# A change to a kernel

A Trainium2 kernel in raw Bass. Each change is traced through the code before it is run; then its result is given, and at the end why.

## The inputs

From the reference program:

~~~python
D_MODEL = 1024
BATCH = 1
SEQ = 1024
DEPTH = 1
HEAD_DIM = 64
N_HEADS = D_MODEL // HEAD_DIM
N_HEADS_SB = N_HEADS // 2
N_HEADS_DIL = N_HEADS - N_HEADS_SB
D_SB = N_HEADS_SB * HEAD_DIM
D_DIL = N_HEADS_DIL * HEAD_DIM
D_IN = 3 * D_SB + 3 * D_DIL
D_FF = 2816
DILATED_PATTERNS = ((128, 1), (512, 4), (2048, 16))
BLOCK = 128
ROPE_THETA = 10000.0
RMS_EPS = 1e-6
HALF_STEP = 0.5
kernel_name = 'hybrid_stickbreak_dilated_macaron'
_drawn_inputs = setup_inputs
def setup_inputs(seed: int = 0) -> dict:
    key = jax.random.key(seed)
    ks = jax.random.split(key, 16)
    def normal(k, shape, scale):
        return jax.random.normal(k, shape, jnp.float32) * scale
    def gain(k, shape):
        return 1.0 + 0.02 * jax.random.normal(k, shape, jnp.float32)
    dm, df = D_MODEL ** -0.5, D_FF ** -0.5
    return {
        'x': normal(ks[0], (BATCH, SEQ, D_MODEL), 1.0),
        'ffn1_norm': gain(ks[1], (DEPTH, D_MODEL)),
        'ffn1_w_gate': normal(ks[2], (DEPTH, D_MODEL, D_FF), dm),
        'ffn1_w_up': normal(ks[3], (DEPTH, D_MODEL, D_FF), dm),
        'ffn1_w_down': normal(ks[4], (DEPTH, D_FF, D_MODEL), df),
        'mix_norm': gain(ks[5], (DEPTH, D_MODEL)),
        'w_in': normal(ks[6], (DEPTH, D_MODEL, D_IN), dm),
        'sb_out_norm': gain(ks[7], (DEPTH, D_SB)),
        'dil_out_norm': gain(ks[8], (DEPTH, D_DIL)),
        'w_out': normal(ks[9], (DEPTH, D_MODEL, D_MODEL), dm),
        'ffn2_norm': gain(ks[10], (DEPTH, D_MODEL)),
        'ffn2_w_gate': normal(ks[11], (DEPTH, D_MODEL, D_FF), dm),
        'ffn2_w_up': normal(ks[12], (DEPTH, D_MODEL, D_FF), dm),
        'ffn2_w_down': normal(ks[13], (DEPTH, D_FF, D_MODEL), df),
        'final_norm': gain(ks[14], (D_MODEL,)),
    }
def setup_inputs(seed=0):
    import zlib
    import numpy as np
    out = dict(_drawn_inputs(seed))
    spreads = {}
    factors = {'ffn1_norm': 5.052,
     'sb_out_norm': 5.703,
     'dil_out_norm': 5.956,
     'ffn2_norm': 8.0,
     'final_norm': 2.873}
    for name, (base, spread) in spreads.items():
        noise = np.random.default_rng([zlib.crc32(name.encode()), seed]).standard_normal(out[name].shape)
        drawn = base * np.exp(spread * noise) if base else spread * noise
        out[name] = jnp.asarray(drawn.astype(out[name].dtype))
    for name, factor in factors.items():
        out[name] = (out[name] * factor).astype(out[name].dtype)
    return out
~~~

## The kernel

This version passes the check below. Parts that the changes do not touch are left out, as marked.

~~~python
from contextlib import ExitStack
import numpy as np
import concourse.bass as bass
from concourse import mybir
F32 = mybir.dt.float32
F32R = mybir.dt.float32r
ALU = mybir.AluOpType
ACT = mybir.ActivationFunctionType
P = 128
SEQ = 1024
D = 1024
DFF = 2816
HEAD = 64
HALF = 512
TT = SEQ // P
KT = D // P
CH = 2
PAIRS = 4
GROUP = D // 2
EPS = 1e-6
SCALE = HEAD ** -0.5
NEG = -1e30
class Norm:
# ... lines 24 to 32 stand in the diff
            self.lo = sem(f"{tag}_lo_split")
    def row_root(self, act, x, t, squares):
        b = self.b
# ... lines 36 to 39 left out
        act.wait_ge(self.square_root, 2 * t + 1)
        act.activation(b.root[:, t:t + 1], b.sumsq[:, t:t + 1], ACT.Sqrt, scale=1.0 / D,
                       bias=b.eps[:, 0:1]).then_inc(self.square_root, 1)
# ... lines 43 to 62 stand in the diff
                if i == 3:
                    last.then_inc(self.turned, 1)
    def hi_part(self, act, r, bank):
        half, f = r // 2, 4 * (r % 2)
        for j in range(4):
            act.wait_ge(self.turned, 4 * r + j + 1)
            act.activation(self.xn_hi[:, f + j, half * HALF:(half + 1) * HALF], self.b.ps[:, bank + j, :], ACT.Copy,
                           scale=self.gain[:, f + j:f + j + 1]).then_inc(self.hi, 1)
    def lo_part(self, dve, r, bank):
        half, f = r // 2, 4 * (r % 2)
        for j in range(4):
            cols = slice(half * HALF, (half + 1) * HALF)
            dve.wait_ge(self.hi, 4 * r + j + 1)
            dve.scalar_tensor_tensor(out=self.xn_lo[:, f + j, cols], in0=self.b.ps[:, bank + j, :],
                                     scalar=self.gain[:, f + j:f + j + 1],
                                     in1=self.xn_hi[:, f + j, cols].bitcast(F32),
                                     op0=ALU.mult, op1=ALU.subtract).then_inc(self.lo, 1)
def address(eng, value):
    return value if isinstance(value, int) else eng.snap(value)
NP = DFF // (2 * P)
A11, A12, S1, S2, S3, A22, S4 = range(7)
KINDS = 7
PRODUCTS_A = 2 * KINDS
PRODUCTS_ALL = PRODUCTS_A * NP
# ... lines 87 to 93 left out
DOWN = ((H11, "w00", 0, True, (0, 0)), (H21, "w10", 4, True, (0, 0)), (HS2, T2_AT, 0, False, (0, 1)),
# ... lines 95 to 99 left out
def ffn_block(nc, b, sem, tag, weights, norm, next_norm, t, scratch, x_src, store, load_x=False, next_weights=None,
              final_gain=None):
    with ExitStack() as ctx:
        w_gate, w_up, w_down = weights
        h_dram, t_dram = scratch
        first_hi, first_lo = b.first_pair
        raw = (b.w_raw, t.up_raw)
# ... lines 107 to 111 left out
        x_hi = [x_part(first_hi, t.xr_hi, kind) for kind in range(KINDS)]
        x_lo = [x_part(first_lo, t.xr_lo, kind) for kind in range(KINDS)]
        x_raw = [t.work[:, i * 2048:(i + 1) * 2048].rearrange("p (k c) -> p k c", c=HALF) for i in range(4)]
        rows = t.work[:, :].rearrange("p (t d) -> p t d", d=D)
# ... lines 116 to 127 left out
        def b_raw(m):
            i = m % SLOTS_B
            if i < 4:
                return raw[i // 2][:, i % 2, :, :].rearrange("p k c -> p (k c)")
            return t.down_raw[:, i - 4, :]
        def b_op(hi, m):
            i = m % SLOTS_B
            return (t.xr_hi if hi else t.xr_lo)[:, i // 2, 2 * (i % 2):2 * (i % 2) + 2, :]
# ... lines 136 to 144 stand in the diff
        silu_done, h_done, h_sum = sem(f"{tag}_silu_done"), sem(f"{tag}_h_done"), sem(f"{tag}_h_sum")
        h_stored = [[sem(f"{tag}_h_stored{part}{i}") for i in range(2)] for part in range(2)]
# ... lines 147 to 151 left out
        stored = sem(f"{tag}_stored")
        if next_weights is not None:
            next_loaded = [sem(f"{tag}_next_w_loaded{i}") for i in range(CH)]
# ... lines 155 to 167 stand in the diff
            def store_h(c, part):
                if part == 0:
# ... lines 170 to 178 left out
            def load_op(m):
                h, w, _, _, _ = DOWN[m // NP]
# ... lines 181 to 183 left out
                elif i < 4:
                    sp.wait_ge(w_split, PRODUCTS_ALL - 4 + i // 2 + 1)
# ... lines 186 to 190 left out
                if w in ("w00", "w10", "w11"):
                    tile, col = int(w[1]), int(w[2])
                    src = w_down[(2 * c + tile) * P:(2 * c + tile + 1) * P, col * HALF:(col + 1) * HALF]
                else:
                    sp.wait_ge(down_moved, 32 * NP)
                    src = t_dram[c, :, w[0], w[1], :]
                sp.dma_start(b_raw(m)[:, HALF:D], src).then_inc(op_loaded[i], 16)
            if load_x:
                for r in range(4):
                    sp.dma_start(rows[:, r, :], x_src[r * P:(r + 1) * P, :]).then_inc(row_loaded[r], 16)
# ... lines 201 to 210 stand in the diff
            load_down(0)
            for c in range(NP):
                if c > 0:
                    store_h(c - 1, 1)
                if c < NP - 1:
                    for mt in range(2):
                        sp.wait_ge(w_split, PRODUCTS_A * c + 2 * A22 + mt + 1)
# ... lines 218 to 243 left out
            if next_weights is not None:
                for i in range(CH):
                    sp.wait_ge(op_split, STEPS_B - 4 + i)
                    sp.dma_start(b.w_raw[:, i, :, :], next_weights[i * P:(i + 1) * P, :].rearrange(
                        "p (k f) -> p k f", k=KT)).then_inc(next_loaded[i], 16)
            for r in range(TT):
                if final_gain is not None:
# ... lines 251 to 253 left out
                sp.dma_start(store[r * P:(r + 1) * P, :], rows[:, r, :]).then_inc(stored, 16)
            if final_gain is not None:
                sp.wait_ge(stored, 16 * TT)
            else:
# ... lines 258 to 277 stand in the diff
            def h_sums(c):
                h = h_buf[c % 2]
# ... lines 280 to 282 left out
                pool.tensor_tensor(h[:, HS1, :], h[:, H12, :], h[:, H22, :], ALU.add).then_inc(h_sum, 1)
                pool.wait_ge(h_sum, 4 * c + 1)
                pool.tensor_tensor(h[:, HS3, :], h[:, H12, :], h[:, H11, :], ALU.subtract).then_inc(h_sum, 1)
                pool.tensor_tensor(h[:, HS2, :], h[:, HS1, :], h[:, H11, :], ALU.subtract).then_inc(h_sum, 1)
                pool.wait_ge(h_sum, 4 * c + 3)
                pool.tensor_tensor(h[:, HS4, :], h[:, H21, :], h[:, HS2, :], ALU.subtract).then_inc(h_sum, 1)
            def down_sums(c):
# ... lines 290 to 292 left out
                pool.tensor_tensor(blk(T1_AT), blk((0, 1)), blk((0, 0)), ALU.subtract).then_inc(t_sum, 1)
                pool.wait_ge(t_sum, 4 * c + 1)
                pool.tensor_tensor(blk(T3_AT), blk((0, 1)), blk((1, 1)), ALU.subtract).then_inc(t_sum, 1)
                pool.wait_ge(t_sum, 4 * c + 2)
                pool.tensor_tensor(blk(T2_AT), blk((1, 1)), blk(T1_AT), ALU.subtract).then_inc(t_sum, 1)
                pool.wait_ge(t_sum, 4 * c + 3)
                pool.tensor_tensor(blk(T4_AT), blk((1, 0)), blk(T2_AT), ALU.subtract).then_inc(t_sum, 1)
# ... lines 300 to 306 left out
        def _(act):
            def weight_hi(n):
                c, kind, mt = n // PRODUCTS_A, n % PRODUCTS_A // 2, n % 2
# ... lines 310 to 316 stand in the diff
            def copy_out(c, p, to, n_done):
                mt = p % 2
# ... lines 319 to 321 left out
                act.activation(keep[:, to[mt], :], b.ps[:, mt, :], ACT.Copy).then_inc(copied, 1)
            def silu(c, at, n_added):
                act.wait_ge(added, 6 * c + n_added)
                act.activation(keep[:, at, :], keep[:, at, :], ACT.Silu).then_inc(silu_done, 1)
            def behind(c, p):
# ... lines 327 to 336 left out
                if p == 10:
# ... lines 338 to 340 left out
                    act.activation(keep[:, silu_out, :], b.ps[:, 0, :], ACT.Silu).then_inc(silu_done, 1)
                if p == 13:
                    silu(c, copied2[0], 5)
            def op_hi(m):
                act.wait_ge(op_loaded[m % SLOTS_B], 32 * (m // SLOTS_B + 1))
                if m < SLOTS_B:
                    act.wait_ge(product, PRODUCTS_ALL - PRODUCTS_A + 2 * (m // 2) + 2)
                else:
# ... lines 349 to 368 stand in the diff
                        act.wait_ge(row_loaded[min(r, 4)], 16)
# ... lines 370 to 402 stand in the diff
            for m in range(SLOTS_B, STEPS_B):
                op_hi(m)
                r = m - (6 * NP + AHEAD)
                if 0 <= r < 4:
                    act.wait_ge(y_added, 4 * 5 + r + 1)
                    next_norm.row_root(act, rows, r, next_squares)
            if next_weights is not None:
                for i in range(CH):
                    act.wait_ge(next_loaded[i], 16)
                    act.activation(b.w_hi[i][:, :, :], b.w_raw[:, i, :, :], ACT.Copy).then_inc(op_hi_done, 1)
# ... lines 413 to 418 left out
        def _(dve):
            def weight_lo(n):
                kind, mt = n % PRODUCTS_A // 2, n % 2
                dve.wait_ge(w_hi_done, n + 1)
                dve.tensor_tensor(ring(False, n % RING), a_raw(kind, mt), ring(True, n % RING).bitcast(F32),
                                  ALU.subtract).then_inc(w_split, 1)
            def add(c, p, at, bank):
# ... lines 426 to 457 left out
            def op_lo(m):
                dve.wait_ge(op_hi_done, m + 1)
                dve.tensor_tensor(b_op(False, m), b_raw(m).rearrange("p (o c) -> p o c", c=HALF),
                                  b_op(True, m).bitcast(F32), ALU.subtract).then_inc(op_split, 1)
            def add_down(i):
                half, cols = DOWN[i][4]
                for j in range(4):
                    r = 4 * half + j
                    dve.wait_ge(step_done, 4 * (NP * (i + 1) - 1) + j + 1)
                    dve.wait_ge(back_loaded, 32)
# ... lines 468 to 477 stand in the diff
                dve.scalar_tensor_tensor(out=rows[:, r, :], in0=rows[:, r, :], scalar=b.rstd[:, r:r + 1],
                                         in1=t.s_raw[:, :, :].rearrange("p a c -> p (a c)"), op0=ALU.mult,
                                         op1=ALU.mult).then_inc(normed, 1)
            def finished(r):
                if final_gain is not None:
                    normed_result(r)
                else:
                    next_norm.row_scale(dve, rows, r)
            if load_x:
                dve.memset(b.eps[:, :], EPS).then_inc(b.eps_set, 1)
            for r in range(4):
                norm.row_scale(dve, rows, r)
            if load_x:
# ... lines 491 to 533 stand in the diff
                    op_lo(m)
            for m in range(SLOTS_B, STEPS_B):
# ... lines 536 to 539 left out
                if 0 <= r < 4:
                    if final_gain is not None and r == 0:
                        dve.wait_ge(gain_loaded, 16)
                    finished(r)
            if next_weights is not None:
                for i in range(CH):
                    dve.wait_ge(op_hi_done, STEPS_B + i + 1)
                    dve.tensor_tensor(b.w_lo[i][:, :, :], b.w_raw[:, i, :, :], b.w_hi[i][:, :, :].bitcast(F32),
                                      ALU.subtract)
                next_norm.lo_part(dve, 0, 4)
                next_norm.lo_part(dve, 1, 4)
            add_down(6)
            for r in range(4, TT):
# ... lines 553 to 577 stand in the diff
                    pe.wait_ge(added, 6 * (c - 1) + 1 + mt)
                if kind == 2 and c > 0:
                    pe.wait_ge(added, 6 * (c - 1) + 5 + mt)
                if kind in (3, 4, 5):
                    pe.wait_ge(copied, 6 * c + 2 * (kind - 3) + 1 + mt)
                if kind == 6:
                    pe.wait_ge(added, 6 * c + 3 + mt)
# ... lines 585 to 590 stand in the diff
                    last = pe.matmul(out, lo[:, k, :], x_hi[kind][:, k, :], start=False, stop=(k == KT // 2 - 1),
                                     skip_group_check=True)
                last.then_inc(product, 1)
            def down(m):
                i, c = m // NP, m % NP
                _, _, bank, opens, _ = DOWN[i]
                hi, lo = b_op(True, m), b_op(False, m)
                pe.wait_ge(op_split, m + 1)
                for j in range(4):
                    if c == 0 and i >= 2:
                        pe.wait_ge(y_added, 4 * (i - 2) + j + 1)
                    out, tok = b.ps[:, bank + j, :], slice(j * P, (j + 1) * P)
# ... lines 603 to 605 left out
                    last = pe.matmul(out, lo[:, 0, tok], hi[:, 1, :], start=False, stop=(c == NP - 1),
                                     skip_group_check=True)
# ... lines 608 to 620 stand in the diff
            for m in range(STEPS_B):
                if m == NP:
                    pe.wait_ge(added, 6 * NP)
                down(m)
                if next_weights is not None and m == 6 * NP + 6:
                    pe.wait_ge(y_added, 4 * 6)
                    next_norm.turn(pe, 0, 4)
# ... lines 628 to 662 left out
def values_done(it, kind, s, j):
    bank = banks_back(it, kind, s, j, 2)
# ... lines 665 to 674 left out
def heads_block(nc, b, sem, norm, w_in, mask, log_count, cos, sin, o_dram, w_out, group_gain):
    with ExitStack() as ctx:
        def sb(name, shape, dt=F32):
            return ctx.enter_context(nc.sbuf_tensor(f"heads_{name}", shape, dt))
# ... lines 679 to 709 left out
        turned, turn_hi_done, turn_split = sem("turned"), sem("turn_hi_done"), sem("turn_split")
# ... lines 711 to 716 left out
        BANK_PV, BANK_TURN, BANK_PROJ = 4, 5, 7
# ... lines 718 to 733 left out
        def _(sp):
            def load_weights(it, kind, piece):
                n = 3 * kind + piece
                slot = n % 2
                first = address(sp, (6 * it + n) * P)
                sp.wait_ge(w_split, 2 + 6 * it + n - 1)
                sp.dma_start(w_raw[slot][:, :, :], w_in[bass.ds(first, P), :].rearrange(
                    "p (k c) -> p k c", k=KT)).then_inc(w_loaded[slot], 16)
            def load_out_weights(f):
                sp.dma_start(b.w_raw[:, f % 2, :, :], w_out[f * P:(f + 1) * P, :].rearrange(
                    "p (k c) -> p k c", k=KT)).then_inc(out_w_loaded[f % 2], 16)
            def swap_halves(it, kind, j):
                sp.wait_ge(proj_free, 1 + HALVES * run(it, kind) + j + 1)
                for head in range(2):
                    for part in range(2):
                        src = head * HEAD + part * 32
# ... lines 750 to 752 left out
            def store_part(it, kind, part):
                cols = slice(part * HALF, (part + 1) * HALF)
                sp.wait_ge(o_copied, 1 + STEPS * run(it, kind) + 4 * part + 4)
                for head in range(2):
                    first = address(sp, kind * GROUP + it * P + head * HEAD)
# ... lines 758 to 789 left out
            sp.wait_ge(b.x_stored, 16 * TT)
            for dst, src in ((mask_f[:, :, :], mask), (log_count_sb[:, :], log_count), (cos_sb[:, :], cos),
                             (sin_sb[:, :], sin)):
                sp.dma_start(dst, src).then_inc(tables_loaded, 16)
# ... lines 794 to 805 left out
        def _(pool):
# ... lines 807 to 813 left out
            def split_weights(it, kind, piece):
# ... lines 815 to 817 left out
                pool.tensor_tensor(w_lo[slot][:, :, :], w_raw[slot][:, :, :], w_hi[slot][:, :, :].bitcast(F32),
                                   ALU.subtract).then_inc(w_split, 1)
            def rotate_cos(it, j):
# ... lines 821 to 824 left out
                pool.tensor_tensor(rot_out[:, :], qk_raw[j % 2][:, :], cos_sb[:, half * HALF:(half + 1) * HALF],
                                   ALU.mult).then_inc(rot_cos, 1)
            def projected_lo(it, j):
# ... lines 828 to 830 left out
                pool.tensor_tensor(qk_lo[SB_KIND][piece][:, cols], qk_raw[j % 2][:, :],
                                   qk_hi[SB_KIND][piece][:, cols].bitcast(F32), ALU.subtract).then_inc(sb_split, 1)
# ... lines 833 to 850 left out
            def split_out_weights(f):
                raw = b.w_raw[:, f % 2, :, :].rearrange("p k c -> p (k c)")
# ... lines 853 to 878 left out
        def _(act):
# ... lines 880 to 908 left out
            def weights_hi(it, kind, s, j, v_turn):
                n = 1 + TURNS * run(it, kind) + turn_index(s, j, v_turn)
                bank = BANK_TURN + turn_index(s, j, v_turn) % 2
# ... lines 912 to 937 left out
            def split_out_weights(f):
# ... lines 939 to 941 left out
                act.activation(norm.xn_hi[:, f, :], b.w_raw[:, f % 2, :, :].rearrange("p k c -> p (k c)"), ACT.Copy,
                               scale=group_gain[:, f:f + 1]).then_inc(out_w_hi_done, 1)
# ... lines 944 to 1010 left out
        def _(dve):
# ... lines 1012 to 1029 left out
            def normalize(it, s, a):
# ... lines 1031 to 1037 left out
                dve.tensor_scalar(weight[s % 2][a][:, keys], weight[s % 2][a][:, keys], row_inv[:, c:c + 1], None,
                                  ALU.mult).then_inc(dil_weights, 1)
# ... lines 1040 to 1044 left out
            def weights_lo(it, kind, s, j, v_turn):
                n = 1 + TURNS * run(it, kind) + turn_index(s, j, v_turn)
                bank = BANK_TURN + turn_index(s, j, v_turn) % 2
# ... lines 1048 to 1070 left out
            def rotate(it, j):
# ... lines 1072 to 1075 left out
                dve.tensor_tensor(rot_swap[j % 2][:, :], rot_swap[j % 2][:, :], sin_sb[:, cols], ALU.mult).then_inc(rot_sin, 1)
                dve.wait_ge(rot_sin, n + 1)
                dve.wait_ge(rot_cos, n + 1)
                dve.tensor_tensor(rot_out[:, :], rot_out[:, :], rot_swap[j % 2][:, :], ALU.add).then_inc(rot_sum, 1)
# ... lines 1080 to 1141 left out
        def _(pe):
# ... lines 1143 to 1194 left out
            def turn_weights(it, kind, s, j, v_turn):
# ... lines 1196 to 1203 left out
                last.then_inc(turned, 1)
            def turn_v(it, kind, half, bank, before):
# ... lines 1206 to 1211 left out
                last.then_inc(turned, 1)
# ... lines 1213 to 1220 left out
            def values_behind(it, kind, s, j, n):
                bank = banks_back(it, kind, s, j, n)
                if bank:
                    it0, kind0, s0, _ = bank
# ... lines 1225 to 1253 left out
            for j in range(HALVES):
                if j == 2:
                    pe.wait_ge(norm.lo, 16)
# ... lines 1257 to 1279 left out
OQ = 256
def output_block(nc, b, sem, w_split_buffers, o_split_buffers, o_dram, x_dram):
    with ExitStack() as ctx:
        def sb(name, shape, dt=F32):
            return ctx.enter_context(nc.sbuf_tensor(f"out_{name}", shape, dt))
        (w_hi, w_lo), (o_hi, o_lo) = w_split_buffers, o_split_buffers
        o_raw = [b.scaled[:, i, :].rearrange("p (f c) -> p f c", c=OQ) for i in range(4)]
        o_sq = sb("o_sq", [P, KT, OQ])
        ones = sb("ones", [P, 1])
        root, rstd = sb("root", [P, 2 * TT]), sb("rstd", [P, 2 * TT])
# ... lines 1290 to 1296 stand in the diff
        QUARTERS = SEQ // OQ
        BANK_SUM = (7, 4, 5, 6)
        SUMS_BEHIND = {1: 0, 3: 1, 9: 2, 15: 3}
        def features(group):
            return slice(group * (KT // 2), (group + 1) * (KT // 2))
        COLS = 2 * OQ // P
        @block.sync
        def _(sp):
# ... lines 1305 to 1323 left out
            for t in range(TT):
                sp.wait_ge(y_added, 4 * t + 4)
                sp.dma_start(x_dram[t * P:(t + 1) * P, :], b.x[:, t, :]).then_inc(stored, 16)
            b.x_stored = stored
        @block.gpsimd
        def _(pool):
            for n in range(2 * QUARTERS):
# ... lines 1331 to 1338 stand in the diff
        def _(act):
            def quarter(q):
                for group in range(2):
                    n = 2 * q + group
                    act.wait_ge(o_loaded[n % 4], 16 * (q // 2 + 1))
                    act.activation(o_hi[:, features(group), q * OQ:(q + 1) * OQ], o_raw[n % 4], ACT.Copy
                                   ).then_inc(o_hi_done, 1)
                for group in range(2):
# ... lines 1347 to 1349 left out
                    act.activation(o_sq[:, features(group), :], o_raw[n % 4], ACT.Square).then_inc(o_squared, 1)
            def roots(q):
                act.wait_ge(sums_ready, q + 1)
                act.activation(root[:, q * COLS:(q + 1) * COLS], b.ps[:, BANK_SUM[q], 0:COLS], ACT.Sqrt,
                               scale=1.0 / GROUP, bias=b.eps[:, 0:1]).then_inc(root_done, 1)
# ... lines 1355 to 1364 left out
        def _(dve):
# ... lines 1366 to 1373 left out
            def reciprocals(q):
                cols = slice(q * COLS, (q + 1) * COLS)
                dve.wait_ge(root_done, q + 1)
                dve.reciprocal(rstd[:, cols], root[:, cols]).then_inc(rstd_done, 1)
# ... lines 1378 to 1381 left out
            for t in range(TT):
# ... lines 1383 to 1391 left out
                for half in range(2):
                    cols = slice(half * HALF, (half + 1) * HALF)
                    for group in range(2):
# ... lines 1395 to 1398 left out
                        dve.scalar_tensor_tensor(out=b.x[:, t, cols], in0=b.ps[:, m % 3, :],
                                                 scalar=rstd[:, 2 * t + group:2 * t + group + 1],
                                                 in1=b.x[:, t, cols], op0=ALU.mult, op1=ALU.add
                                                 ).then_inc(y_added, 1)
# ... lines 1403 to 1409 stand in the diff
                        last = pe.matmul(b.ps[:, BANK_SUM[q], c:c + 1],
                                         o_sq[:, group * (KT // 2), tt * P:(tt + 1) * P], ones[:, :],
# ... lines 1412 to 1414 left out
            for t in range(TT):
# ... lines 1416 to 1436 left out
    def __init__(self, sb, work=None):
# ... lines 1438 to 1443 left out
def constants():
    half = HEAD // 2
# ... lines 1446 to 1450 left out
    ident = np.eye(P, dtype=np.float32)
# ... lines 1452 to 1460 left out
def build(nc, a, out):
    x_dram = nc.dram_tensor("x_between", [SEQ, D], F32, kind="Internal").ap()
    o_dram = nc.dram_tensor("o_between", [D, SEQ], F32, kind="Internal").ap()
    with ExitStack() as ctx:
        def sem(name):
            return ctx.enter_context(nc.semaphore(name))
        def sb(name, shape, dt=F32):
            return ctx.enter_context(nc.sbuf_tensor(name, shape, dt))
        b = Buffers()
# ... lines 1470 to 1475 stand in the diff
        b.w_hi = [sb(f"w_hi{t}", [P, KT, P], F32R) for t in range(CH)]
        b.w_lo = [sb(f"w_lo{t}", [P, KT, P], F32R) for t in range(CH)]
        b.first_pair = [sb(f"first_{n}", [P, KT, SEQ], F32R) for n in ("hi", "lo")]
        b.constants_loaded, b.eps_set = sem("constants_loaded"), sem("eps_set")
        b.constants = [(b.ident[:, :], a["ident_c"])] + [
# ... lines 1481 to 1493 left out
        with nc.sbuf_tensor("x_second", [P, TT * D], F32) as work:
# ... lines 1495 to 1533 left out
~~~

## The check

Each version is built for the chip and then run in the instruction-level simulator with its race detector on. The run must end, and the outputs must be finite and agree with the reference within bounds. A version can fail by a data race, a semaphore race, a deadlock, NaN or inf, wrong values, a read of memory that it has not written, or a refusal by the build. The simulator fills memory that was never written with NaN and refuses most reads of bytes that still belong to an earlier tile.

## Change 1, to the kernel above

~~~diff
--- before.py
+++ after.py
@@ -24,9 +24,8 @@
     def __init__(self, sem, tag, b, gain, xn_hi, xn_lo):
         self.b, self.gain, self.xn_hi, self.xn_lo = b, gain, xn_hi, xn_lo
         self.square_root = sem(f"{tag}_sum_of_squares_and_root")
-        self.rstd = sem(f"{tag}_rstd")
+        self.rows = sem(f"{tag}_rstd_and_scaled_rows")
         if gain is not None:
-            self.scaled = sem(f"{tag}_scaled")
             self.turned = sem(f"{tag}_turned")
         if xn_hi is not None:
             self.hi = sem(f"{tag}_hi_split")
@@ -43,20 +42,20 @@
     def row_reciprocal(self, dve, t):
         b = self.b
         dve.wait_ge(self.square_root, 2 * t + 2)
-        dve.reciprocal(b.rstd[:, t:t + 1], b.root[:, t:t + 1]).then_inc(self.rstd, 1)
-        dve.wait_ge(self.rstd, t + 1)
+        dve.reciprocal(b.rstd[:, t:t + 1], b.root[:, t:t + 1]).then_inc(self.rows, 1)
+        dve.wait_ge(self.rows, t + 1 if self.gain is None else 2 * t + 1)
     def row_scale(self, dve, x, t):
         self.row_reciprocal(dve, t)
         if t >= 4:
             dve.wait_ge(self.turned, 8)
         dve.tensor_scalar(self.b.scaled[:, t % 4, :], x[:, t, :], self.b.rstd[:, t:t + 1], None, ALU.mult
-                          ).then_inc(self.scaled, 1)
+                          ).then_inc(self.rows, 1)
     def turn(self, pe, r, bank, read=0):
         b, half, f = self.b, r // 2, 4 * (r % 2)
         if read:
             pe.wait_ge(self.lo, read)
         for i in range(4):
-            pe.wait_ge(self.scaled, 4 * half + i + 1)
+            pe.wait_ge(self.rows, 2 * (4 * half + i + 1))
             for j in range(4):
                 last = pe.transpose(b.ps[:, bank + j, i * P:(i + 1) * P],
                                     b.scaled[:, i, (f + j) * P:(f + j + 1) * P], b.ident[:, :])
@@ -136,9 +135,9 @@
         squares = [first_hi[:, 6 + i, :] for i in range(2)]
         next_squares = [t.wr_hi[:, 2 * i:2 * i + 2, :].rearrange("p a c -> p (a c)") for i in range(2)]
         row_loaded = [sem(f"{tag}_row_loaded{i}") for i in range(5)] if load_x else None
-        gate_up_loaded = [sem(f"{tag}_{n}_loaded") for n in ("gate", "up")]
+        gate_up_loaded = [[sem(f"{tag}_{n}_loaded{tile}") for tile in range(2)] for n in ("gate", "up")]
         down_moved = sem(f"{tag}_down_loaded_and_sums_stored")
-        raw_copied, raw_copied21, x_sum = sem(f"{tag}_x_raw"), sem(f"{tag}_x_raw21"), sem(f"{tag}_x_sum")
+        raw_copied, raw_joined, x_sum = sem(f"{tag}_x_raw_copied"), sem(f"{tag}_x_raw_joined"), sem(f"{tag}_x_sum")
         x_hi_done, x_split = sem(f"{tag}_x_hi_done"), sem(f"{tag}_x_split")
         w_sum, w_hi_done, w_split = sem(f"{tag}_w_sum"), sem(f"{tag}_w_hi_done"), sem(f"{tag}_w_split")
         product, copied, added = sem(f"{tag}_product"), sem(f"{tag}_copied"), sem(f"{tag}_added")
@@ -155,13 +154,22 @@
         if final_gain is not None:
             gain_loaded, normed = sem(f"{tag}_final_gain"), sem(f"{tag}_normed")
         block = ctx.enter_context(nc.Block())
-        TURNS_X = ((0, 0, 0), (0, 4, 4), (1, 4, 4), (1, 0, 4))
+        X_PIECES = 16
+        def x_piece(kind, j):
+            return 4 * kind + j + 1 if kind < 4 else X_PIECES + kind - 3
+        BANK_X = {(0, j): 4 + j for j in range(4)}
+        BANK_X.update({(1, 0): 2, (1, 1): 3, (1, 2): 6, (1, 3): 7})
+        BANK_X.update({(2, j): 4 + j for j in range(4)})
+        BANK_X.update({(3, j): 6 + j % 2 for j in range(4)})
         @block.sync
         def _(sp):
+            def load_tile(mt, c, tile):
+                w = (w_gate, w_up)[mt]
+                sp.dma_start(raw[mt][:, tile, :, :], w[(2 * c + tile) * P:(2 * c + tile + 1) * P, :].rearrange(
+                    "p (k f) -> p k f", k=KT)).then_inc(gate_up_loaded[mt][tile], 16)
             def load_columns(mt, c):
-                w = (w_gate, w_up)[mt]
-                sp.dma_start(raw[mt][:, :, :, :], w[2 * c * P:2 * (c + 1) * P, :].rearrange(
-                    "(t p) (k f) -> p t k f", p=P, k=KT)).then_inc(gate_up_loaded[mt], 16)
+                for tile in range(2):
+                    load_tile(mt, c, tile)
             def load_down(c):
                 sp.dma_start(t.down_raw[:, :, :], w_down[2 * c * P:2 * (c + 1) * P, :].rearrange(
                     "(t p) d -> p t d", p=P)).then_inc(down_moved, 16)
@@ -201,10 +209,12 @@
                     if r == 0:
                         for dst, src in b.constants:
                             sp.dma_start(dst, src).then_inc(b.constants_loaded, 16)
-                load_columns(0, 0)
-                load_columns(1, 0)
+                load_tile(0, 0, 0)
+                load_tile(1, 0, 0)
                 sp.dma_start(rows[:, 4:TT, :], x_src[HALF:SEQ, :].rearrange("(t p) d -> p t d", p=P)
                              ).then_inc(row_loaded[4], 16)
+                load_tile(0, 0, 1)
+                load_tile(1, 0, 1)
             else:
                 load_columns(0, 0)
                 load_columns(1, 0)
@@ -258,20 +268,32 @@
                 b.x_stored = stored
         @block.gpsimd
         def _(pool):
+            def join_x(kind):
+                for j in range(4):
+                    pool.wait_ge(x_split, x_piece(kind, j))
+                    pool.tensor_tensor(x_raw[kind][:, j, :], x_hi[kind][:, j, :].bitcast(F32),
+                                       x_lo[kind][:, j, :].bitcast(F32), ALU.add).then_inc(raw_joined, 1)
             def weight_sums(c):
                 for mt in range(2):
-                    pool.wait_ge(gate_up_loaded[mt], 16 * (c + 1))
+                    pool.wait_ge(gate_up_loaded[mt][1], 16 * (c + 1))
                     if c > 0:
                         pool.wait_ge(w_split, PRODUCTS_A * (c - 1) + 2 * S4 + mt + 1)
                     pool.tensor_tensor(a_raw(S1, mt), raw[mt][:, 1, 0:4, :], raw[mt][:, 1, 4:8, :], ALU.add
                                        ).then_inc(w_sum, 1)
                 for mt in range(2):
+                    pool.wait_ge(gate_up_loaded[mt][0], 16 * (c + 1))
                     pool.wait_ge(w_sum, 8 * c + SUM_AT[S1] + mt + 1)
                     pool.tensor_tensor(a_raw(S3, mt), a_raw(S3, mt), a_raw(A11, mt), ALU.subtract
                                        ).then_inc(w_sum, 1)
+                if c == 0:
+                    join_x(0)
+                    join_x(1)
                 for mt in range(2):
                     pool.wait_ge(w_split, PRODUCTS_A * c + 2 * S1 + mt + 1)
                     pool.tensor_tensor(a_raw(S2, mt), a_raw(S1, mt), a_raw(A11, mt), ALU.subtract).then_inc(w_sum, 1)
+                if c == 0:
+                    pool.wait_ge(raw_copied, 8)
+                    pool.tensor_tensor(x_raw[3], x_raw[3], x_raw[2], ALU.subtract).then_inc(raw_joined, 1)
                 for mt in range(2):
                     pool.wait_ge(w_split, PRODUCTS_A * c + 2 * S2 + mt + 1)
                     pool.tensor_tensor(a_raw(S4, mt), a_raw(A12, mt), a_raw(S2, mt), ALU.subtract).then_inc(w_sum, 1)
@@ -310,7 +332,7 @@
                 if kind in SUM_AT:
                     act.wait_ge(w_sum, 8 * c + SUM_AT[kind] + mt + 1)
                 else:
-                    act.wait_ge(gate_up_loaded[mt], 16 * (c + 1))
+                    act.wait_ge(gate_up_loaded[mt][kind == A22], 16 * (c + 1))
                 if n >= RING:
                     act.wait_ge(product, n - RING + 1)
                 act.activation(ring(True, n % RING), a_raw(kind, mt), ACT.Copy).then_inc(w_hi_done, 1)
@@ -349,20 +371,27 @@
                     act.wait_ge(step_done, 4 * (m - SLOTS_B + 1))
                 act.activation(b_op(True, m), b_raw(m).rearrange("p (o c) -> p o c", c=HALF), ACT.Copy
                                ).then_inc(op_hi_done, 1)
+            def piece_hi(kind, j):
+                f = 4 * kind + j
+                act.wait_ge(norm.turned, f + 1)
+                act.activation(x_hi[kind][:, j, :], b.ps[:, BANK_X[kind, j], :], ACT.Copy,
+                               scale=norm.gain[:, f:f + 1]).then_inc(x_hi_done, 1)
+            def raw_copy(kind, to, j):
+                f = 4 * (kind - 2) + j
+                act.wait_ge(norm.turned, 4 * kind + j + 1)
+                act.activation(x_raw[to][:, j, :], b.ps[:, BANK_X[kind, j], :], ACT.Copy,
+                               scale=norm.gain[:, f:f + 1]).then_inc(raw_copied, 1)
+            def sum_hi(kind, j):
+                act.wait_ge(x_sum, 4 * (kind - 2) + j + 1)
+                act.activation(x_hi[kind][:, j, :], x_raw[0][:, j, :], ACT.Copy).then_inc(x_hi_done, 1)
             def operand_hi(kind):
-                src = {0: 0, 1: 1, 2: 0, 3: 0, 4: 3, 5: 1, 6: 2}[kind]
-                if kind == 1:
-                    act.wait_ge(raw_copied21, 4)
-                if kind in (0, 6):
-                    act.wait_ge(raw_copied, 4 if kind == 0 else 8)
-                if kind in (2, 3, 4, 5):
-                    act.wait_ge(x_sum, {2: 4, 3: 9, 4: 8, 5: 10}[kind])
-                act.activation(x_hi[kind], x_raw[src], ACT.Copy).then_inc(x_hi_done, 1)
-            def raw_rows(r, at, f):
-                for j in range(4):
-                    act.wait_ge(norm.turned, 4 * r + j + 1)
-                    act.activation(x_raw[at][:, j, :], b.ps[:, TURNS_X[r][2] + j, :], ACT.Copy,
-                                   scale=norm.gain[:, f + j:f + j + 1]).then_inc(raw_copied, 1)
+                if kind == 4:
+                    act.wait_ge(raw_joined, 9)
+                if kind == 5:
+                    act.wait_ge(x_sum, 9)
+                if kind == 6:
+                    act.wait_ge(raw_copied, 8)
+                act.activation(x_hi[kind], x_raw[{4: 3, 5: 1, 6: 2}[kind]], ACT.Copy).then_inc(x_hi_done, 1)
             def row_roots(which):
                 for r in which:
                     if load_x:
@@ -370,33 +399,40 @@
                     norm.row_root(act, rows, r, squares)
             if load_x:
                 act.wait_ge(b.eps_set, 1)
+                act.activation(b.table_use[:, 0:1], b.eps[:, 0:1], ACT.Sqrt)
             row_roots(range(4))
             if load_x:
                 act.wait_ge(b.constants_loaded, 16 * len(b.constants))
             else:
                 act.wait_ge(b.x_stored, 16 * TT)
-            raw_rows(0, 0, 0)
-            operand_hi(0)
             weight_hi(0)
             weight_hi(1)
-            row_roots(range(4, TT))
+            for j in range(4):
+                piece_hi(0, j)
+            piece_hi(1, 0)
+            piece_hi(1, 1)
             weight_hi(2)
             weight_hi(3)
-            operand_hi(1)
-            raw_rows(2, 2, 4)
+            row_roots((4, 5))
+            piece_hi(1, 2)
+            piece_hi(1, 3)
+            row_roots((6, 7))
             weight_hi(4)
             weight_hi(5)
-            operand_hi(2)
+            for j in range(4):
+                raw_copy(2, 3, j)
+                sum_hi(2, j)
             weight_hi(6)
             weight_hi(7)
+            for j in range(4):
+                raw_copy(3, 2, j)
+                sum_hi(3, j)
             for n in range(PRODUCTS_ALL):
-                if n == 0:
-                    act.wait_ge(norm.turned, 16)
                 behind(n // PRODUCTS_A, n % PRODUCTS_A)
                 if n + RING < PRODUCTS_ALL:
                     weight_hi(n + RING)
-                if n in (1, 3, 5, 7):
-                    operand_hi(3 + n // 2)
+                if n in (1, 3, 5):
+                    operand_hi(4 + n // 2)
                 m = n - (PRODUCTS_ALL - PRODUCTS_A + SLOTS_B)
                 if 0 <= m < SLOTS_B:
                     op_hi(m)
@@ -468,10 +504,34 @@
                     at = rows[:, r, cols * HALF:(cols + 1) * HALF]
                     dve.scalar_tensor_tensor(out=at, in0=b.ps[:, DOWN[i][2] + j, :], scalar=0.5, in1=at,
                                              op0=ALU.mult, op1=ALU.add).then_inc(y_added, 1)
+            def piece_lo(kind, j):
+                f = 4 * kind + j
+                dve.wait_ge(x_hi_done, x_piece(kind, j))
+                dve.scalar_tensor_tensor(out=x_lo[kind][:, j, :], in0=b.ps[:, BANK_X[kind, j], :],
+                                         scalar=norm.gain[:, f:f + 1], in1=x_hi[kind][:, j, :].bitcast(F32),
+                                         op0=ALU.mult, op1=ALU.subtract).then_inc(x_split, 1)
+            def x_difference(kind, j):
+                f = 4 * (kind - 2) + j
+                dve.wait_ge(norm.turned, 4 * kind + j + 1)
+                dve.scalar_tensor_tensor(out=x_raw[0][:, j, :], in0=b.ps[:, BANK_X[kind, j], :],
+                                         scalar=norm.gain[:, f:f + 1], in1=x_raw[0][:, j, :], op0=ALU.mult,
+                                         op1=ALU.subtract).then_inc(x_sum, 1)
+            def sum_lo(kind, j):
+                dve.wait_ge(x_hi_done, x_piece(kind, j))
+                dve.tensor_tensor(x_lo[kind][:, j, :], x_raw[0][:, j, :], x_hi[kind][:, j, :].bitcast(F32),
+                                  ALU.subtract).then_inc(x_split, 1)
+            def differences(kind):
+                x_difference(kind, 0)
+                x_difference(kind, 1)
+                sum_lo(kind, 0)
+                x_difference(kind, 2)
+                sum_lo(kind, 1)
+                x_difference(kind, 3)
+                sum_lo(kind, 2)
+                sum_lo(kind, 3)
             def operand_lo(kind):
-                src = {0: 0, 1: 1, 2: 0, 3: 0, 4: 3, 5: 1, 6: 2}[kind]
-                dve.wait_ge(x_hi_done, kind + 1)
-                dve.tensor_tensor(x_lo[kind], x_raw[src], x_hi[kind].bitcast(F32), ALU.subtract
+                dve.wait_ge(x_hi_done, x_piece(kind, 0))
+                dve.tensor_tensor(x_lo[kind], x_raw[{4: 3, 5: 1, 6: 2}[kind]], x_hi[kind].bitcast(F32), ALU.subtract
                                   ).then_inc(x_split, 1)
             def normed_result(r):
                 next_norm.row_reciprocal(dve, r)
@@ -491,43 +551,34 @@
                 dve.wait_ge(b.constants_loaded, 16 * len(b.constants))
             else:
                 dve.wait_ge(b.x_stored, 16 * TT)
-            for j in range(4):
-                dve.wait_ge(norm.turned, 4 + j + 1)
-                dve.tensor_scalar(x_raw[1][:, j, :], b.ps[:, 4 + j, :], norm.gain[:, 4 + j:5 + j], None, ALU.mult
-                                  ).then_inc(raw_copied21, 1)
-            operand_lo(0)
             weight_lo(0)
             weight_lo(1)
+            for j in range(4):
+                piece_lo(0, j)
+            piece_lo(1, 0)
+            piece_lo(1, 1)
+            weight_lo(2)
+            weight_lo(3)
+            piece_lo(1, 2)
+            piece_lo(1, 3)
             for r in range(4, TT):
                 norm.row_scale(dve, rows, r)
-            weight_lo(2)
-            weight_lo(3)
-            operand_lo(1)
-            for j in range(4):
-                dve.wait_ge(norm.turned, 12 + j + 1)
-                dve.scalar_tensor_tensor(out=x_raw[0][:, j, :], in0=b.ps[:, 4 + j, :],
-                                         scalar=norm.gain[:, j:j + 1], in1=x_raw[0][:, j, :], op0=ALU.mult,
-                                         op1=ALU.subtract).then_inc(x_sum, 1)
-            dve.wait_ge(raw_copied, 8)
-            for j in range(4):
-                dve.scalar_tensor_tensor(out=x_raw[3][:, j, :], in0=b.ps[:, 4 + j, :],
-                                         scalar=norm.gain[:, j:j + 1], in1=x_raw[2][:, j, :], op0=ALU.mult,
-                                         op1=ALU.subtract).then_inc(x_sum, 1)
             weight_lo(4)
             weight_lo(5)
-            operand_lo(2)
-            dve.wait_ge(x_split, 3)
-            dve.tensor_tensor(x_raw[0], x_raw[2], x_raw[0], ALU.subtract).then_inc(x_sum, 1)
+            dve.wait_ge(raw_joined, 4)
+            differences(2)
             weight_lo(6)
             weight_lo(7)
+            differences(3)
             for n in range(PRODUCTS_ALL):
                 behind(n // PRODUCTS_A, n % PRODUCTS_A)
                 if n + RING < PRODUCTS_ALL:
                     weight_lo(n + RING)
-                if n in (1, 3, 5, 7):
-                    operand_lo(3 + n // 2)
-                if n == 2:
-                    dve.wait_ge(x_sum, 9)
+                if n in (1, 3, 5):
+                    operand_lo(4 + n // 2)
+                if n == 0:
+                    dve.wait_ge(raw_joined, 8)
+                    dve.wait_ge(x_sum, 8)
                     dve.tensor_tensor(x_raw[1], x_raw[1], x_raw[0], ALU.subtract).then_inc(x_sum, 1)
                 m = n - (PRODUCTS_ALL - PRODUCTS_A + SLOTS_B)
                 if 0 <= m < SLOTS_B:
@@ -553,25 +604,30 @@
                 finished(r)
         @block.tensor
         def _(pe):
-            def turn(r):
-                half, f, bank = TURNS_X[r]
-                if r == 2:
-                    pe.wait_ge(raw_copied21, 4)
-                if r == 3:
-                    pe.wait_ge(raw_copied, 8)
+            def turn(kind, pieces):
+                half, first = int(kind > 1), 4 * (kind % 2)
                 for i in range(4):
-                    pe.wait_ge(norm.scaled, 4 * half + i + 1)
-                    for j in range(4):
-                        last = pe.transpose(b.ps[:, bank + j, i * P:(i + 1) * P],
-                                            b.scaled[:, i, (f + j) * P:(f + j + 1) * P], b.ident[:, :])
+                    pe.wait_ge(norm.rows, 2 * (4 * half + i + 1))
+                    for j in pieces:
+                        last = pe.transpose(b.ps[:, BANK_X[kind, j], i * P:(i + 1) * P],
+                                            b.scaled[:, i, (first + j) * P:(first + j + 1) * P], b.ident[:, :])
+                        if i == 3:
+                            last.then_inc(norm.turned, 1)
+            def turn_first():
+                for i in range(4):
+                    pe.wait_ge(norm.rows, 2 * (i + 1))
+                    for kind, j in ((0, 0), (0, 1), (0, 2), (0, 3), (1, 0), (1, 1)):
+                        f = 4 * kind + j
+                        last = pe.transpose(b.ps[:, BANK_X[kind, j], i * P:(i + 1) * P],
+                                            b.scaled[:, i, f * P:(f + 1) * P], b.ident[:, :])
                         if i == 3:
                             last.then_inc(norm.turned, 1)
             def gate_up(n):
                 c, p = n // PRODUCTS_A, n % PRODUCTS_A
                 kind, mt = p // 2, p % 2
-                if c == 0:
-                    pe.wait_ge(x_split, kind + 1)
                 pe.wait_ge(w_split, n + 1)
+                if c == 0 and kind == 2:
+                    pe.wait_ge(raw_copied, mt + 1)
                 if kind == 0 and c > 0:
                     pe.wait_ge((silu_done, h_done)[mt], 4 * (c - 1) + 3)
                 if kind == 1 and c > 0:
@@ -585,6 +641,8 @@
                 out = b.ps[:, BANK_OF[kind] + mt, :]
                 hi, lo = ring(True, n % RING), ring(False, n % RING)
                 for k in range(KT // 2):
+                    if c == 0 and mt == 0:
+                        pe.wait_ge(x_split, x_piece(kind, k))
                     pe.matmul(out, hi[:, k, :], x_hi[kind][:, k, :], start=(OPENS[kind] and k == 0), stop=False,
                               skip_group_check=True)
                     pe.matmul(out, hi[:, k, :], x_lo[kind][:, k, :], start=False, stop=False, skip_group_check=True)
@@ -608,13 +666,21 @@
                     last.then_inc(step_done, 1)
             if load_x:
                 pe.wait_ge(b.constants_loaded, 16 * len(b.constants))
-            turn(0)
-            turn(1)
+            turn_first()
             gate_up(0)
-            turn(2)
+            turn(1, (2, 3))
             gate_up(1)
-            turn(3)
-            for n in range(2, PRODUCTS_ALL):
+            gate_up(2)
+            turn(2, range(4))
+            gate_up(3)
+            gate_up(4)
+            pe.wait_ge(raw_copied, 4)
+            turn(3, (0, 1))
+            gate_up(5)
+            pe.wait_ge(x_sum, 6)
+            pe.wait_ge(raw_copied, 6)
+            turn(3, (2, 3))
+            for n in range(6, PRODUCTS_ALL):
                 gate_up(n)
             pe.wait_ge(silu_done, 4 * NP - 1)
             pe.wait_ge(h_done, 4 * NP - 1)
@@ -1290,7 +1356,7 @@
         o_loaded = [sem(f"out_o_loaded{i}") for i in range(4)]
         x_loaded = [sem(f"out_x_loaded{t}") for t in range(TT // 2)]
         o_hi_done, o_split, o_squared = sem("out_o_hi_done"), sem("out_o_split"), sem("out_o_squared")
-        o_halved, o_folded, stored = sem("out_o_halved"), sem("out_o_folded"), sem("out_x_stored")
+        o_folded, stored = sem("out_o_folded"), sem("out_x_stored")
         ones_set, sums_ready, root_done, rstd_done = (sem(f"out_{n}") for n in ("ones", "sums", "root", "rstd"))
         y_ready, y_added = sem("out_y_ready"), sem("out_y_added")
         block = ctx.enter_context(nc.Block())
@@ -1331,8 +1397,8 @@
                 first = n % 2 * (KT // 2)
                 pool.wait_ge(o_squared, n + 1)
                 pool.tensor_tensor(o_sq[:, first:first + 2, :], o_sq[:, first:first + 2, :],
-                                   o_sq[:, first + 2:first + 4, :], ALU.add).then_inc(o_halved, 1)
-                pool.wait_ge(o_halved, n + 1)
+                                   o_sq[:, first + 2:first + 4, :], ALU.add).then_inc(o_folded, 1)
+                pool.wait_ge(o_folded, 2 * n + 1)
                 pool.tensor_tensor(o_sq[:, first, :], o_sq[:, first, :], o_sq[:, first + 1, :], ALU.add
                                    ).then_inc(o_folded, 1)
         @block.scalar
@@ -1403,7 +1469,7 @@
         @block.tensor
         def _(pe):
             def sums(q):
-                pe.wait_ge(o_folded, 2 * q + 2)
+                pe.wait_ge(o_folded, 4 * q + 4)
                 for tt in range(OQ // P):
                     for group in range(2):
                         c = 2 * tt + group
@@ -1470,6 +1536,7 @@
         b.ps = ctx.enter_context(nc.psum_tensor("banks", [P, 8, HALF], F32))
         b.ident = sb("ident_sb", [P, P])
         gains = sb("gains_sb", [P, 4, KT])
+        b.table_use = sb("table_use", [P, 1])
         b.eps, b.sumsq, b.root, b.rstd = sb("eps", [P, 1]), sb("sumsq", [P, TT]), sb("root", [P, TT]), sb("rstd", [P, TT])
         b.scaled = sb("scaled_rows", [P, 4, D])
         b.w_raw = sb("w_raw", [P, CH, KT, P])
~~~

### Trace

1. Hunks in order.
- Norm: `rstd` and `scaled` merge into `rows`, two increments per row.
- Declarations: one `gate_up_loaded` per weight tile; `raw_copied21` becomes `raw_joined`.
- Maps: `x_piece` and `BANK_X` over banks 2 to 7.
- SP: `load_tile`, with tile 1 after rows 4..7.
- Pool: `join_x` and the `x_raw[3]` subtraction.
- ACT: `piece_hi`, `raw_copy`, `sum_hi`, shorter `operand_hi`, and a Sqrt into `table_use`.
- DVE: `piece_lo`, `x_difference`, `sum_lo`.
- PE: `turn_first`, partial `turn`, x waits inside the `k` loop.
- Output block: `o_halved` folds into `o_folded`. Build: `table_use`, 4 bytes per partition.

2. Does `rows` count correctly? Row t gives 2t+1 at the reciprocal and 2t+2 at the scale, both on VectorE, whose queue the Trainium skill's PSUM page calls strict FIFO. The scale waits `2 * t + 1`, and PE waits `2 * (4 * half + i + 1)`: 2, 4, 6, 8, then 10 to 16. With `gain` None only reciprocals count, so `t + 1` is right. Scaled rows 4..7 wait `turned` 8, which is six from `turn_first` plus two from `turn(1, (2, 3))`. All readers of slots 0..3 are then done.

3. Tile loads. A11 and A12 lie in tile 0 and wait index 0; A22 waits index `True`, which is 1. S1 reads only tile 1 and waits `[1]`; S3 adds the wait on `[0]`. At c the threshold is 16(c+1), with one DMA per semaphore per c. S2 and S4 come later on Pool and through `w_split`. The counts hold.

4. First PE trips. `turn_first` fills banks 4..7 with pieces (0,j) and banks 2,3 with (1,0),(1,1). `gate_up(0)` waits `x_split` 1..4. That needs ACT `piece_hi(0,j)` and DVE `piece_lo(0,j)`, both placed before anything that needs turned 7. `BANK_OF` is left out; the copy lines read `b.ps[:, mt, :]` for early products, consistent with kind 0 in banks 0,1. `turn(1, (2, 3))` then reuses banks 6,7, whose pieces (0,2),(0,3) were read by x_split 4. `gate_up(2)` waits x_split 5..8, so banks 2 and 3 have been read even if kind 1 opens them.

5. Second half. `turn(2)` writes banks 4..7 after x_split 8, so (1,2),(1,3) are free. It waits rows 16: DVE scales rows 4..7 after `piece_lo(1,3)`, and ACT does roots 4..7 around `piece_hi(1,2)` and `(1,3)`. Neither needs `turn(2)`, so there is no cycle.
`gate_up(4)` waits raw_copied 1 and x_split 9..12; `gate_up(5)` waits raw_copied 2. x_split 12 implies x_sum 4, so with `pe.wait_ge(raw_copied, 4)` banks 6,7 are free for (3,0),(3,1). Those give turned 13, 14. PE then waits x_sum 6 and raw_copied 6. ACT and DVE reach both without turned 15, since DVE does `x_difference(3,0)`, `(3,1)`, `sum_lo(3,0)` before `(3,2)`. The rest reaches 16. No hang.

6. Aliasing: `x_raw` and `rows` share `t.work`; x_raw[0] is rows 0,1 and x_raw[3] is rows 6,7. `join_x(0)` waits x_split 1, which follows `turned`, which follows all four scales, hence the roots. In the second block DVE has waited `x_stored` before any x_split, so the stored rows are safe too. `raw_copy(2,3,j)` waits turned 9+j, after all scales of rows 4..7. Squares use `first_hi` rows 6,7 while pieces of kinds 0 and 1 already exist. `x_part` is left out, so their separation cannot be checked from the print.

7. Values. x_raw[0] = X11 and x_raw[1] = X21 by hi+lo. Kind 2 turns half 1, features 0..3: X12, so x_raw[0] becomes X12−X11. Kind 3 turns X22, so x_raw[0] becomes X22−X12+X11, the old kind 3 operand. Pool gives x_raw[3] = X12−X22 after raw_copied 8, as before. DVE at n = 0 gives x_raw[1] minus x_raw[0] after raw_joined 8 and x_sum 8. Sources 3, 1, 2 for kinds 4, 5, 6 match. In-place rewrites of x_raw[0] in kind 3 follow `sum_lo(2,j)`, which waited for `sum_hi(2,j)`. Does hi+lo lose X11? At most the rounding of the small low part is lost.

8. Later operands. x_piece(4..6) is 17, 18, 19; ACT and DVE make them at n = 1, 3, 5 and PE needs them at products 8, 10, 12. ACT's n = 1 waits raw_joined 9; Pool reaches it after S2 (w_split 5,6) and raw_copied 8. S4 needs w_split 8, given before DVE's loop. `weight_hi(8)` needs product 1. No cycle.

9. Bank sharing. `raw_copy(2,3,j)` on ACT and `x_difference(2,j)` on DVE wait the same `turned` value and both read bank 4+j; kind 3 does this on banks 6,7. Nothing orders the two reads. The skill's PSUM page says simultaneous reads by two engines of one bank and quadrant raise PSUM_COLLISION on the chip. That is a real hazard on silicon. Does the simulator's detector count it? Both only read, and they write different places (x_raw[3] or x_raw[2] against x_raw[0]), so no stored bytes depend on their order. Every overwrite by PE waits for both readers. Whether read against read is flagged is not shown; this remains the chief risk.

10. Output fold: Pool waits `2 * n + 1` between its two adds, and PE waits 4q+4, two groups of two: 4, 8, 12, 16. Correct. `table_use` is written after `eps_set` and never read. Semaphores: +2 per feed-forward block, minus three `scaled` and one `o_halved`, so no growth.

11. Could a left-out line still wait an old `x_split` count? That cannot be settled from the printed lines.

12. Weighing: counts, order, aliasing and algebra close. The riskiest new write is the reuse of banks 6,7 by `turn(3, (2, 3))`, closed by `pe.wait_ge(x_sum, 6)` and `pe.wait_ge(raw_copied, 6)`. The unordered pair of reads in step 9 is the one candidate, as a bank conflict, if read pairs are counted. The forecast is a narrow pass.

Verdict before the run: it passes the check (chance of passing: 57 in 100).

### Result

The version failed with a data race.

~~~text
PsumBankConflict: PSUM bank conflict (core 0): DVE READ(banks) and the earlier Activation READ(banks) both use PSUM bank 4, partitions 0-31, and nothing orders them: the earlier instruction is Activation instruction #32 and engine DVE is only synchronized with Activation instructions through #31.
Prior Instruction I-1099 : ACT Activation wait:S[ffn1_norm_turned]>=9 out=[dt.float32@ffn1_work_set+6144:[[8192, 128], [1, 512]]] in=[dt.float32@banks_set+2048:[[4096, 128], [1, 512]], 0, dt.float32@gains_sb_set:[[32, 128], [1, 1]], 0] func=ActivationFunctionType.Copy  update:S[ffn1_x_raw_copied]++1
Current Instruction I-2227 : DVE TensorScalarPtr wait:S[ffn1_norm_turned]>=9 out=[dt.float32@ffn1_work_set:[[8192, 128], [1, 512]]] in=[dt.float32@banks_set+2048:[[4096, 128], [1, 512]], dt.float32@gains_sb_set:[[32, 128], [1, 1]], dt.float32@ffn1_work_set:[[8192, 128], [1, 512]]] op0=AluOpType.mult reverse0=False op1=AluOpType.subtract reverse1=False apply_transpose=False is_tensor_scalar_addr=False is_scalar_tensor_tensor=True is_tensor_tensor_scan=False negate_second_output=False  update:S[ffn1_x_sum]++1
~~~

## Trying a fix

Step 9 found this pair: Activation I-1099 is `raw_copy(2, 3, 0)`, DVE I-2227 `x_difference(2, 0)`; both wait `ffn1_norm_turned` 9 and read bank 4. DVE, synchronized through #31, misses #32. Every `x_difference` must wait for its matching copy, in kind 3 also.

~~~diff
--- before.py
+++ after.py
@@ -513,5 +513,5 @@
             def x_difference(kind, j):
                 f = 4 * (kind - 2) + j
-                dve.wait_ge(norm.turned, 4 * kind + j + 1)
+                dve.wait_ge(raw_copied, f + 1)
                 dve.scalar_tensor_tensor(out=x_raw[0][:, j, :], in0=b.ps[:, BANK_X[kind, j], :],
                                          scalar=norm.gain[:, f:f + 1], in1=x_raw[0][:, j, :], op0=ALU.mult,
~~~

`f + 1` is 1 to 4 for kind 2 and 5 to 8 for kind 3, exactly the matching `raw_copy`, whose own wait carries `turned` to DVE. ACT places each copy before the `sum_hi` that needs the difference, and PE's waits for 6 come after copies reachable without its last turn, so no cycle appears. The main risk is a later conflict that this early stop hid, perhaps in a left-out line. Chance of passing: 85 in 100.

The patched version passed the check.

The run confirms that ordering each difference behind its copy cures the bank conflict in kinds 2 and 3; the patched version was not run on a chip. One wording is too strong: "Every `x_difference` must wait for its matching copy". Making `raw_copy` wait for `x_sum` would order the pair as well. The patch also holds VectorE behind ScalarE's earlier queue entries: `x_difference(2, 1)` now follows `sum_hi(2, 0)`, which stands before `raw_copy(2, 3, 1)`.

## Why change 1 failed

The deciding rule, from the Trainium skill's PSUM page, is that two engines that access one bank and quadrant at the same time collide, reads against reads included. A chip is exposed too: overlapping ScalarE and VectorE reads raise `PSUM_COLLISION` and can return wrong data. Before the change each of turns 2 and 3 had one reading engine, with `pe.wait_ge(raw_copied, 8)` between them.

The trace in hindsight. Step 9 found the exact pair and cited the rule, then discounted it: "Both only read, and they write different places". It reasoned from the bytes that the accesses leave behind, and left open whether the detector flags a read against a read. The rule includes reads against reads, so the pair was ground enough to forecast a failure.

The printed diff showed it as well. In the removed code ScalarE read turn 2 and VectorE read turn 3, both in banks 4 to 7. The change gave each kind 2 and 3 turn a second reading engine. Kinds 0 and 1 also have two, but there `piece_lo` waits `x_hi_done`, which the matching `piece_hi` raises; the patched version gives `x_difference` the same kind of wait.

Step 12 repeated the mistake: it says that order closes while it still names the unordered pair as the one candidate, and it forecasts a pass.

A smaller slip: step 10 counts "minus three `scaled`" without showing it. The printed lines show only that `scaled` was made when `gain` is not None.

To carry over. When a change gives a PSUM bank and quadrant a second engine that accesses it, check that waits order the accesses of the two engines, reads against reads included. Waiting on the same producer count orders neither against the other.
